# A change to a kernel

A Trainium2 kernel in Tile. Each change is traced through the code before it is run; then its result is given, and at the end why.

## The inputs

From the reference program:

~~~python
D_MODEL = 1024
BATCH = 1
SEQ = 512
DEPTH = 2
N_META = 16
Q_BLOCK = 128
GROUP_HEAD_DIM = 64
D_MIX = D_MODEL
ATTN_HEADS = 8
ATTN_HEAD_DIM = 64
D_ATTN = ATTN_HEADS * ATTN_HEAD_DIM
D_CONV = D_MIX // 4
D_SC = D_MIX - D_ATTN - D_CONV
CONV_KERNEL = 31
SC_KERNEL = 3
D_FF = 2816
FFN_KERNEL = 3
RMS_EPS = 1e-6
LN_EPS = 1e-5
IN_SPLITS = (D_ATTN, D_ATTN, D_ATTN, ATTN_HEADS,
             D_CONV, D_CONV,
             D_SC, D_SC, D_SC)
D_IN = sum(IN_SPLITS)
NEG_INF = -1e30
kernel_name = "hymba_style_fox_conformer_shortconv_hybrid"
_drawn_inputs = setup_inputs
def setup_inputs(seed: int = 0) -> dict:
    key = jax.random.key(seed)
    ks = jax.random.split(key, 20)
    f32 = jnp.float32
    def nrm(k, shape, scale):
        return jax.random.normal(k, shape, f32) * scale
    def gain(k, shape):
        return 1.0 + 0.05 * jax.random.normal(k, shape, f32)
    x = jax.random.normal(ks[0], (BATCH, SEQ, D_MODEL), f32)
    meta_tokens = nrm(ks[1], (N_META, D_MODEL), 1.0)
    col_scale = np.ones((D_IN,), np.float32)
    f0 = 3 * D_ATTN
    col_scale[f0:f0 + ATTN_HEADS] = 0.1
    w_in = nrm(ks[2], (DEPTH, D_MODEL, D_IN), D_MODEL ** -0.5) * jnp.asarray(col_scale)
    b_forget = jax.random.uniform(ks[3], (DEPTH, ATTN_HEADS), f32, 3.0, 6.0)
    return {
        "x": x,
        "meta_tokens": meta_tokens,
        "mix_pre_g": gain(ks[4], (DEPTH, D_MODEL)),
        "mix_post_g": gain(ks[5], (DEPTH, D_MODEL)),
        "w_in": w_in,
        "b_forget": b_forget,
        "a_dw_w": nrm(ks[6], (DEPTH, CONV_KERNEL, D_CONV), CONV_KERNEL ** -0.5),
        "a_dw_b": nrm(ks[7], (DEPTH, D_CONV), 0.02),
        "a_ln_g": gain(ks[8], (DEPTH, D_CONV)),
        "a_ln_b": nrm(ks[9], (DEPTH, D_CONV), 0.02),
        "a_pw_w": nrm(ks[10], (DEPTH, D_CONV, D_CONV), D_CONV ** -0.5),
        "sc_conv_w": nrm(ks[11], (DEPTH, SC_KERNEL, D_SC), SC_KERNEL ** -0.5),
        "head_g": gain(ks[12], (DEPTH, D_MIX)),
        "w_out": nrm(ks[13], (DEPTH, D_MIX, D_MODEL), D_MIX ** -0.5),
        "ffn_pre_g": gain(ks[14], (DEPTH, D_MODEL)),
        "ffn_post_g": gain(ks[15], (DEPTH, D_MODEL)),
        "ffn_w_up": nrm(ks[16], (DEPTH, D_MODEL, 2 * D_FF), D_MODEL ** -0.5),
        "ffn_conv_w": nrm(ks[17], (DEPTH, FFN_KERNEL, 2 * D_FF), FFN_KERNEL ** -0.5),
        "ffn_w_down": nrm(ks[18], (DEPTH, D_FF, D_MODEL), D_FF ** -0.5),
    }
def setup_inputs(seed=0):
    import zlib
    import numpy as np
    out = dict(_drawn_inputs(seed))
    spreads = {}
    factors = {'a_ln_b': 4.381}
    for name, (base, spread) in spreads.items():
        noise = np.random.default_rng([zlib.crc32(name.encode()), seed]).standard_normal(out[name].shape)
        drawn = base * np.exp(spread * noise) if base else spread * noise
        out[name] = __import__('jax').numpy.asarray(drawn.astype(out[name].dtype))
    for name, factor in factors.items():
        out[name] = (out[name] * factor).astype(out[name].dtype)
    return out
~~~

## The kernel

This version passes the check below. Parts that the changes do not touch are left out, as marked.

~~~python
from collections import deque
from contextlib import ExitStack
import concourse.bass as bass
import concourse.tile as tile
from concourse import mybir
from concourse._compat import with_exitstack
from concourse.masks import make_identity, make_upper_triangular
F32 = mybir.dt.float32
F32R = mybir.dt.float32r
BF16 = mybir.dt.bfloat16
AF = mybir.ActivationFunctionType
ALU = mybir.AluOpType
P = 128
D = 1024
KD = D // P
L = 528
N_META = 16
H = L // 2
# ... lines 19 to 21 left out
CK = 31
# ... lines 23 to 88 left out
def wide_ids(chunks):
    out = set(range(1, FIRST["ffn_w_down"]))
    for i, c in enumerate(chunks):
        if c[0] == "w_out" or (c[0] == "ffn_w_down" and c[2] + c[3] == NF):
# ... lines 93 to 95 left out
            if m == KD - 1:
                out.update(range(i + 2, i + 1 + FIRST[c[0]]))
# ... lines 98 to 103 left out
    def __init__(self, time=None):
        self.time = time
# ... lines 106 to 115 left out
        if self.open or any(u.time is None for u in self.users):
            return None
        return max((u.time for u in self.users), default=0.0)
class Ring:
    def __init__(self, bufs, taken=()):
        bufs = range(bufs) if isinstance(bufs, int) else bufs
        self.slots = deque(Slot() for _ in range(len(bufs) - len(taken)))
# ... lines 123 to 127 left out
        slot.buf = self.slots.popleft().buf
        self.slots.append(slot)
class When:
    def __init__(self, get):
        self.get = get
    @property
    def time(self):
        toks = self.get()
        return None if toks is None else Flow.ready(toks)
# ... lines 137 to 148 left out
class Flow:
# ... lines 150 to 159 left out
    def op(self, eng, us, fn, after=(), prio=1, lat=0.0, takes=()):
        tok = Tok()
        self.n += 1
        waits = list(after) + [Head(r) for r, _ in takes]
        self.pend.setdefault(eng, []).append((prio, self.n, us, fn, waits, tok, lat, self.now, takes))
        self.free.setdefault(eng, 0.0)
        return tok
    def mm(self, us):
        self.pe += us
        return Tok(self.pe + 0.17)
    def thread(self, gen, first=False):
        self.threads.insert(0 if first else len(self.threads), [gen, [Tok(self.pe)]])
    def grab(self, ring, slot=None):
# ... lines 173 to 189 left out
        return all(t[0] in self.lasting for t in self.threads) and all(o[0] >= 2 for ops in self.pend.values() for o in ops)
    def run(self, stop=None):
        while True:
# ... lines 193 to 216 left out
            if eng is not None:
                self.pend[eng].remove(o)
                _, _, us, fn, _, tok, lat, _, takes = o
# ... lines 220 to 222 left out
                self.free[eng] = start + us
                tok.time = start + us + lat
# ... lines 225 to 245 left out
def tile_hybrid_trunk(ctx: ExitStack, tc: tile.TileContext, xT, wflat, pv_d, out):
# ... lines 247 to 249 left out
    def T(pool, shape, dt, tag, bufs=None):
        uid[0] += 1
        kw = {} if bufs is None else {"bufs": bufs}
        return pool.tile(list(shape), dt, tag=tag, name=f"{tag}_{uid[0]}", **kw)
    const = ctx.enter_context(tc.tile_pool(name="const", bufs=1))
    keep = ctx.enter_context(tc.tile_pool(name="keep", bufs=1))
    wp = ctx.enter_context(tc.tile_pool(name="wp", bufs=3))
# ... lines 257 to 305 left out
    flow = Flow()
# ... lines 307 to 309 left out
    def half_sl(hf):
        return slice(H * hf, H * (hf + 1))
    def load_h(pool, src, prio=0):
        t = T(pool, [P, KD, L], F32, "h", 1)
        at = {(hf, k0): flow.op("sp", dma_us(2 * H), lambda k0=k0, hf=hf: nc.sync.dma_start(
            t[:, k0:k0 + 2, half_sl(hf)], src[:, k0:k0 + 2, half_sl(hf)]), prio=prio + 3 * hf, lat=dma_lat(2 * H))
# ... lines 316 to 337 left out
        return T(wx[0], [P, WCHUNK], F32R, tag) if i in wide else T(wp, [P, CHUNK], F32R, tag)
    def prep_one():
# ... lines 340 to 345 left out
        raw = T(wp, [P, CHUNK], F32, "raw", 3)
        nc.sync.dma_start(raw[:, :sz], wflat[offs[i]:offs[i] + P * sz].rearrange("(p s) -> p s", p=P))
        hi, lo = wtile(i, "whi"), wtile(i, "wlo")
        nc.scalar.copy(hi[:, :sz], raw[:, :sz])
# ... lines 350 to 358 left out
    def split_ahead():
# ... lines 360 to 363 left out
        raw = T(wp, [P, CHUNK], F32, "raw", 3)[:, :z - a]
        nc.sync.dma_start(raw, wflat[offs[i]:offs[i] + P * sz].rearrange("(p s) -> p s", p=P)[:, a:z])
        hi, lo = (T(wx[0], [P, WCHUNK], F32R, tag)[:, :z - a] for tag in ("whi", "wlo"))
        nc.scalar.copy(hi, raw)
# ... lines 368 to 381 left out
    def act(us, fn, *after, **kw):
        return flow.op("act", us, fn, after, **kw)
    def dve(us, fn, *after, **kw):
        return flow.op("dve", us, fn, after, **kw)
    def gp(us, fn, *after, **kw):
        return flow.op("pool", us, fn, after, **kw)
    def dma(out, in_, *after, **kw):
        return flow.op("sp", 0.35, lambda: nc.sync.dma_start(out, in_), after, **kw)
    class Early:
# ... lines 391 to 394 left out
        def begin(self, hf, i, *after):
# ... lines 396 to 398 left out
            flow.thread(self.steps(hf, i, after))
            flow.lasting.append(flow.threads[-1][0])
        def steps(self, hf, i, after):
            a, z = self.spans[hf]
            halves = (hf,) if a >= H * hf and z <= H * (hf + 1) else (0, 1)
            there = {k: When(lambda k=k: [t for h in halves for t in self.y_at[k, h]]
# ... lines 405 to 430 left out
        flow.now = flow.pe = max([flow.now, flow.pe] + list(flow.free.values()))
# ... lines 432 to 447 left out
    def plan_block(i, prio):
# ... lines 449 to 452 left out
        slot = Slot()
# ... lines 454 to 463 left out
        def high():
            box["hi"] = wtile(i, "whi")
            nc.scalar.copy(box["hi"][:, :sz], box["raw"][:, :sz])
        def low():
            lo = wtile(i, "wlo")
            nc.vector.tensor_sub(lo[:, :sz], box["raw"][:, :sz], box["hi"][:, :sz].bitcast(F32))
# ... lines 470 to 481 left out
        got = flow.op(queue, dma_us(sz), load, behind if queue == "wdma" else (), prio=prio, lat=dma_lat(sz), takes=[(raws, slot)])
        if queue == "sp":
            behind[:] = [got]
        a = act(act_us(sz), high, got, *fetched, prio=prio, takes=[(ring, b.slot)])
        filled[:] = [a]
        b.tok = dve(dve_us(sz), low, a, prio=prio)
# ... lines 488 to 509 left out
    class First:
# ... lines 511 to 514 left out
        def alone(self, hf, both, *ids):
            slots = [(yield from flow.grab(pring[0]["mm" if both else "s"], self.slot[hf, ids[0]]))]
            t = mmt(slots[0].buf) if both else psum[:, slots[0].buf]
            for j, i in enumerate(ids):
                self.ps[hf, i] = t[:, j, :self.n[hf]] if both else t[:, :self.n[hf]]
                yield [self.ws[i].tok]
                for k in range(KD):
                    yield [When(lambda: self.at.get((hf, k)))]
# ... lines 523 to 525 left out
        def steps(self, hf, *group):
# ... lines 527 to 538 left out
            for k in range(KD):
                yield [When(lambda: self.at.get((hf, k - k % 2)))]
# ... lines 541 to 548 left out
    class Norms:
# ... lines 550 to 559 left out
        def square(self, key, k, src, n, *after, prio=1):
            apart = self.alone.get(key, self.apart.get(key[0], 0))
            s = self.sums.setdefault(key, {"parts": {}})
            us = act_us(2 * n)
# ... lines 564 to 567 left out
            if k == 0:
                a = act(us, lambda: squares(lambda: T(self.pool, [P, 2, H], F32, "acc", 2)[:, :, :n]), *after,
                        prio=prio, takes=[(self.acc, slot)])
                s["acc"], s["at"] = box, a
            else:
                a = act(us, lambda: squares(lambda: self.c_tile(n)), *after, prio=prio, takes=[(self.c, slot)])
                if k < KD - 2 * apart:
                    s["at"] = dve(dve_us(2 * n), lambda: nc.vector.tensor_add(s["acc"]["c"], s["acc"]["c"], box["c"]),
                                  a, s["at"], prio=prio)
# ... lines 577 to 584 left out
            box, slot = {"tiles": (0,)}, Slot()
# ... lines 586 to 591 left out
        def factor(self, key, n, out=None):
# ... lines 593 to 597 left out
            for j in range(n_parts):
                yield [When(lambda: there(j))]
# ... lines 600 to 604 left out
                tiles = box.get("tiles", (0, 1))
# ... lines 606 to 611 left out
            us, vs = act_us(n), dve_us(n)
# ... lines 613 to 616 left out
            a = act(us, ln, tok, prio=-1, takes=[(self.rs, mine)])
            b = act(us, lambda: nc.scalar.activation(s["t"], s["t"], AF.Exp, scale=-0.5), a, prio=-1)
            c = act(us, lambda: nc.scalar.activation(s["r"], s["t"], AF.Square), b, prio=-1)
# ... lines 620 to 632 left out
    def pre_norm(norms, key, hg, hg_at, a, z, at, hf, prio):
# ... lines 634 to 636 left out
        def pair(k, prio):
# ... lines 638 to 641 left out
            c = act(act_us(2 * n), lambda: nc.scalar.copy(hi, y), f, prio=prio)
# ... lines 643 to 646 left out
    def post_norm(norms, key, nkey, h, h_at, a, z, yp, g, g_next, at, hf, prio, out_at, y_out, on_pe=()):
# ... lines 648 to 693 left out
        for k in on_pe:
# ... lines 695 to 698 left out
            out_at[hf, k] = act(act_us(2 * n), lambda k=k, t=t: nc.scalar.copy(h[:, k:k + 2, a:z], t),
# ... lines 700 to 704 left out
    class Front:
        def __init__(self, pool, first):
            self.pool, self.first, self.at = pool, first, {}
            self.conv, self.apads, self.sigs = [], [], []
            for j in range(2):
                self.sigs.append(T(pool, [P, L], F32, ("sccx", "cxp")[j]))
                apad = T(pool, [P, L + CK - 1], F32, "apad", 2)
                nc.gpsimd.memset(apad[:, :CK - 1], 0.0)
                self.apads.append(apad)
                self.conv.append(T(pool, [P, L], F32, "cacc", 2))
        def gated(self, hf, j, tok, rz=None, rz_at=None):
            first, us = self.first, act_us(H)
            sig = self.sigs[j][:, half_sl(hf)]
            gate, got = first.ps[hf, 2 * j], first.ps[hf, 2 * j + 1]
# ... lines 719 to 722 left out
            b = act(us, lambda: nc.scalar.activation(sig, src, AF.Exp, scale=-1.0), b)
            a = b if rz is None else a
            b = act(us, lambda: nc.scalar.activation(sig, sig, AF.Ln, bias=c_one), b)
            b = act(us, lambda: nc.scalar.activation(sig, sig, AF.Exp, scale=-1.0), b)
            if rz is not None:
                b = dve(dve_us(H), lambda: nc.vector.tensor_mul(sig, sig, rz), b, prio=0)
            self.at[hf, j] = d = dve(dve_us(H), lambda: nc.vector.tensor_mul(
                self.apads[j][:, CK - 1 + H * hf:CK - 1 + H * (hf + 1)], got, sig), b, prio=0)
            for i in range(2):
                first.slot[hf, 2 * j + i].close(a, d)
    def mixer(l, ypool, first, close_first, spans, front, rz0_at):
# ... lines 734 to 739 left out
        if not begun_front:
            front = Front(ms.enter_context(tc.tile_pool(name=f"mq{l}", bufs=1, reuse_waits="tile")), first)
        mq = front.pool
        mp = ms.enter_context(tc.tile_pool(name=f"mp{l}", bufs=1, reuse_waits="tile"))
# ... lines 744 to 746 left out
        conv, apads, gated_at, gated = front.conv, front.apads, front.at, front.gated
        def tap(j, i):
            src = apads[j][:, i:i + L]
            if i == 0:
                nc.vector.tensor_scalar(conv[j], in0=src, scalar1=col("a_dw_w", CK * j),
                                        scalar2=col("a_dw_b", j), op0=ALU.mult, op1=ALU.add)
            else:
                nc.vector.scalar_tensor_tensor(conv[j], in0=src, in1=conv[j], scalar=col("a_dw_w", CK * j + i),
                                               op0=ALU.mult, op1=ALU.add)
        taps = []
        def conv_taps():
            last = [gated_at[1, j] for j in range(2)]
            for i in range(CK):
                for j in range(2):
                    last[j] = dve(stt_us(L), lambda j=j, i=i: tap(j, i), last[j], prio=4 if i < CK - LATE else 0.5)
            taps.extend(last)
        def renorm(k):
            c = half_sl(0)
# ... lines 765 to 773 left out
            a = act(act_us(2 * H), lambda: nc.scalar.copy(hi, box["t"]), d, prio=1)
# ... lines 775 to 792 left out
        flow.thread(firsts())
        flow.run(lambda: not flow.threads)
        sc, sc_at = {}, {}
        def sc_c(j):
            t = sc[j] = T(mq, [P, L], F32, "sccx")
            def use(hf, ps, tok, rz=None):
                c = half_sl(hf)
# ... lines 800 to 802 left out
                    return [e]
                sc_at[j, "c", hf] = act(act_us(H), lambda: nc.scalar.copy(t[:, c], ps), tok)
                return [sc_at[j, "c", hf]]
            return use
        def sc_x(j):
            t = sc[j]
            cx = T(mq, [P, L + 2], F32, "cxp")
            nc.gpsimd.memset(cx[:, :2], 0.0)
            got = []
            def shift(i):
                if i == 2:
                    nc.vector.tensor_scalar(t, in0=cx[:, 2:], scalar1=col("sc_w", 3 * j + 2), scalar2=None, op0=ALU.mult)
                else:
                    nc.vector.scalar_tensor_tensor(t, in0=cx[:, i:i + L], scalar=col("sc_w", 3 * j + i), in1=t,
                                                   op0=ALU.mult, op1=ALU.add)
            def use(hf, ps, tok, rz=None):
                c = half_sl(hf)
                got.append(dve(dve_us(H), lambda: nc.vector.tensor_mul(cx[:, 2 + H * hf:2 + H * (hf + 1)], ps, t[:, c]),
                               tok, sc_at[j, "c", hf], prio=0))
                if hf:
                    d = got
                    for i in (2, 0, 1):
                        d = [dve(stt_us(L), lambda i=i: shift(i), *d, prio=3)]
                    sc_at[j, "x"] = d[0]
                return [got[-1]]
            return use
        def sc_b(j):
            t = sc[j]
            def use(hf, ps, tok):
                c = half_sl(hf)
                d = dve(dve_us(H), lambda: nc.vector.tensor_mul(t[:, c], ps, t[:, c]), tok, sc_at[j, "x"], prio=0)
                sc_at[j, "b", hf] = d
                if hf:
                    flow.thread(sc_norm(j), True)
                return [d]
            return use
        evacs = []
        for i, make in ((4, sc_c), (5, sc_x)):
            use = make(0)
            for hf in range(2):
                evacs += use(hf, first.ps[hf, i], first.tok[hf, 5], rz0 if hf == 0 else None)
        flow.run(lambda: all(t.time is not None for t in evacs + renormed + list(gated_at.values())))
        close_first()
        ap = ms.enter_context(tc.tile_pool(name=f"ap{l}", bufs=1, side="right", reuse_waits="tile"))
        banks = {"mm": Ring((0, 1)), "s1": Ring((3, 4)), "st": Ring((5, 6)), "acc": Ring((2, 7))}
        rings = {"p": Ring(NPT), "rs": Ring(2)}
        def bank(kind):
            slot = yield from flow.grab(banks[kind])
            return psum[:, slot.buf], slot
        def proj(use):
            blk = yield from flow_w()
            w = blk.w
            for hf in range(2):
                d, slot = yield from bank("mm")
                d = d[:, :H]
                for k in range(KD):
                    mm3({hf: d}, w, [k], u_rhs, start=k == 0, stop=k == KD - 1)
                    tok = flow.mm(3 * mm_us(H))
                    if k < KD - 1:
                        yield
                if hf:
                    blk.slot.close(tok)
                slot.close(*use(hf, d, tok))
                yield
        def ytiles(i):
            return (T(ypool, [P, L], F32R, f"yhi{i}"), T(ypool, [P, L], F32R, f"ylo{i}"))
        def rsq(x, slot, eps, tok, prio=1):
            mine = Slot()
            box = {}
            us = act_us(H)
            def ln():
                box["r"], box["t"] = (T(mp, [P, H], F32, f"rs_{i}", 2) for i in "rt")
                nc.scalar.activation(box["r"], x, AF.Ln, bias=c_eps[eps] if eps else 0.0)
            a = act(us, ln, tok, prio=prio, takes=[(rings["rs"], mine)])
            b = act(us, lambda: nc.scalar.activation(box["r"], box["r"], AF.Exp, scale=-0.5), a, prio=prio)
            c = act(us, lambda: nc.scalar.activation(box["t"], box["r"], AF.Square), b, prio=prio)
            d = dve(dve_us(H), lambda: nc.vector.scalar_tensor_tensor(
                box["t"], in0=x, scalar=eps, in1=box["t"], op0=ALU.add, op1=ALU.mult), c, prio=prio)
            slot.close(a, d)
            e = dve(dve_us(H), lambda: nc.vector.scalar_tensor_tensor(
# ... lines 883 to 889 stand in the diff
            box, mine, e = rsq(x, slot, eps, tok)
            f = dve(stt_us(H), lambda: nc.vector.scalar_tensor_tensor(
                yt[:, c], in0=yt[:, c], scalar=gcol("head_g", i), in1=box["t"], op0=ALU.mult, op1=ALU.mult), e)
            mine.close(f)
            g = act(act_us(H), lambda: nc.scalar.copy(yhi[:, c], yt[:, c]), f)
            d = dve(dve_us(H), lambda: nc.vector.tensor_sub(ylo[:, c], yt[:, c], yhi[:, c].bitcast(F32)), g)
            y_at[i, hf] = [g, d]
            return d
        def plain_head_norm(i, yt, sq, toks, waits=()):
            sqs = [act(act_us(H), lambda hf=hf: nc.scalar.activation(sq[:, half_sl(hf)], yt[:, half_sl(hf)], AF.Square),
                       toks[hf], *waits) for hf in range(2)]
            out = []
            for hf in range(2):
                yield [sqs[hf]]
                ps, slot = yield from bank("mm")
                nc.tensor.matmul(ps[:, :H], lhsT=bd, rhs=sq[:, half_sl(hf)], start=True, stop=True)
                out.append(head_norm(i, yt, hf, ps[:, :H], slot, RMS_EPS, flow.mm(4 * mm_us(H))))
                yield
            return out
        def sc_norm(j):
            sq = T(mq, [P, L + 2], F32, "cxp")[:, :L]
            yield from plain_head_norm(6 + j, sc[j], sq, [sc_at[j, "b", hf] for hf in range(2)])
            sc_done[j] = True
        sc_done = {}
        fx = T(ap, [P, 5, HEADS], F32, "fx")
        nc.gpsimd.memset(fx, 0.0)
        vals = T(ap, [P, 5, HEADS, DH], F32, "vals")
        nc.gpsimd.memset(vals[:, 4], 0.0)
        pw_place[0] = lambda: T(ap, [P, 1024], F32R, "pw")
        gt = T(ap, [P, 5, HEADS], F32, "gt")
        causal = T(ap, [P, 400], BF16, "causal")
        nc.gpsimd.memset(causal, 0.0)
        nc.gpsimd.affine_select(out=causal[:, 400 - P:], in_=causal[:, 400 - P:], compare_op=ALU.is_ge, fill=NEG, base=0,
                                pattern=[[-1, P]], channel_multiplier=1)
        kh = [[T(ap, [P, L], F32R, f"k{i}{p}") for p in range(2)] for i in range(4)]
        qh = [[T(ap, [P, L], F32R, f"q{i}{p}") for p in range(2)] for i in range(4)]
        def rows(hd):
            main = DH * (hd % 2)
            aux = DH - main
            return slice(main, main + DH), slice(aux, aux + DH), slice(aux + 32, aux + 33)
        for i in range(4):
            _, other, mrow = rows(i)
            aux = other.start
            mset(kh[i][0][other], 0.0)
            mset(kh[i][0][mrow], 1.0)
            mset(qh[i][0][aux:aux + 32], 1.0)
            mset(qh[i][0][aux + 32:aux + 64], 0.0)
        g_hl = [T(mp, [P, L], F32, "sq", 2)[:HEADS].bitcast(F32R) for _ in range(2)]
        pts = [T(ap, [P, P0[5]], F32, f"p{i}") for i in range(NPT)]
        for t in pts:
            nc.gpsimd.memset(t[:, P0[4]:], 0.0)
        v_at = {}
        def v_proj(j):
            blks = []
            for _ in range(2):
                blks.append((yield from flow_w()))
            wv = [b.w for b in blks]
            nw = wv[0][0].shape[-1]
            fs, vs = [], []
            def out(b, n, ps, tok):
                src = ps[:n, :256].rearrange("p (h d) -> p h d", d=DH)
                c = _COLS["b_forget"]
                a = act(act_us(256), lambda: nc.scalar.copy(vals[:n, b, 4 * j:4 * j + 4], src), tok)
                vs.append(a)
                if nw == 256:
                    return [a]
                fs.append(dve(0.2, lambda: nc.vector.tensor_add(fx[:n, b, :], ps[:n, 256:nw], pv[:n, c:c + HEADS]),
                              tok, prio=0))
                return [a, fs[-1]]
            for b in range(5):
                n = min(P, L - P * b)
                ps, slot = yield from bank("mm")
                for k in range(KD):
                    w = wv[k // 4]
                    for p, (wi, ui) in enumerate(((0, 0), (0, 1), (1, 0))):
                        nc.tensor.matmul(ps[:n, :nw],
                                         lhsT=(uhi, ulo)[ui][:, k, P * b:P * b + n],
                                         rhs=w[wi][:, k % 4, :],
                                         start=k == 0 and p == 0, stop=k == KD - 1 and p == 2)
                    tok = flow.mm(3 * mm_us(nw))
# ... lines 970 to 977 left out
            if nw > 256:
                flow.thread(forget_gate(fs), True)
        def forget_gate(toks):
# ... lines 981 to 1000 left out
            for b0, b1 in ((0, 3), (3, 5)):
# ... lines 1002 to 1008 left out
                a = act(act_us(w), lambda ps=ps, c=c, w=w: nc.scalar.copy(g_hl[0][:, c], ps[:HEADS, :w]),
# ... lines 1010 to 1026 left out
        def q_proj(j):
            free = [When(lambda hd=hd: st_at.get(hd)) for hd in (2 * j - 4, 2 * j - 3)] if j > 1 else [zero]
# ... lines 1029 to 1039 left out
            def use(hf, ps, tok):
                out = []
                for hd in (2 * j, 2 * j + 1):
                    c = half_sl(hf)
# ... lines 1044 to 1054 left out
        def k_proj(j):
            def high(hd, c, ps):
                main = rows(hd)[0]
                nc.scalar.copy(kh[hd % 4][0][main, c], ps[main])
# ... lines 1059 to 1062 left out
            def use(hf, ps, tok):
                out = []
                for hd in (2 * j, 2 * j + 1):
                    c = half_sl(hf)
# ... lines 1067 to 1083 left out
        def maxima():
            for hd in range(HEADS):
                yield [When(lambda: k_at.get(hd)), When(lambda: q_at[hd] if hd // 2 in k2_at else None),
                       When(lambda: gate_at.get(hd))] + ([When(lambda: begun.get(hd - 1))] if hd else [])
# ... lines 1088 to 1168 left out
        def weighing():
            flat = slice(N_META, L)
            for pr in range(HEADS // 2):
                pair = (2 * pr, 2 * pr + 1)
                yield [When(lambda: v_at.get(pr // 2))] + [When(lambda hd=hd: p_at.get((hd, "all"))) for hd in pair]
# ... lines 1174 to 1179 left out
                us = 0.18
                for b in range(5):
                    s0 = max(N_META, P * b)
                    val = lambda hd, b=b: vals[:, b, hd, :]
                    if b == 0:
                        both(z[:, :N_META], val, lambda hd: p_box[hd][:, :N_META], True, True)
                        us += 0.22
                    both(x[:, s0 - N_META:L - N_META], val,
                         lambda hd, b=b, s0=s0: p_box[hd][:, P0[b] + s0 - P * b:P0[b + 1]], b == 0, b == 4)
                    us += max(0.22, 4 * mm_us(L - s0))
# ... lines 1190 to 1194 left out
                us += 0.44 + 4 * mm_us(P - N_META) + 4 * mm_us(L - P)
                tok = flow.mm(us)
# ... lines 1197 to 1199 left out
                yt, sq = T(mp, [P, L], F32, "yta", 2), T(mp, [P, L], F32, "sq", 2)
                s2 = T(mp, [P, L], F32, "s2", 1)
                zq = T(mp, [P, 2 * N_META], F32, "zq", 2)
                waits = norm_at.get(pr - 2, [zero])
                w = L - N_META
                a = act(act_us(w), lambda: nc.scalar.activation(s2[:, flat], y[:, :w], AF.Square), tok, *s2_at, prio=0)
                c = act(act_us(w), lambda: nc.scalar.activation(sq[:, flat], x[:, :w], AF.Square), tok, *waits, prio=0)
                g = act(act_us(2 * N_META), lambda: nc.scalar.activation(zq, z[:, :2 * N_META], AF.Square), tok, prio=0)
                h0 = act(act_us(N_META), lambda: nc.scalar.copy(yt[:, :N_META], z[:, :N_META]), tok, *waits)
                h1 = act(act_us(w), lambda: nc.scalar.copy(yt[:, flat], x[:, :w]), tok, *waits)
                d0 = dve(0.19, lambda: nc.vector.tensor_add(sq[:, :N_META], zq[:, :N_META], zq[:, N_META:]), g, *waits, prio=0)
                d1 = dve(dve_us(w), lambda: nc.vector.tensor_add(sq[:, flat], sq[:, flat], s2[:, flat]), a, c, prio=0)
                y_slot.close(a)
                x_slot.close(c, h1)
                z_slot.close(g, h0)
                s2_at[:] = [d1]
                att[pr] = yt, sq
                acc_at[pr] = [h0, h1, d0, d1]
                yield
        s2_at = []
        def exponentials():
            for hd in range(HEADS):
                yield [When(lambda: max_at.get(hd)), When(lambda: q2_at.get(hd))]
                for b in range(5):
                    spans = [(0, N_META), (N_META, L)] if b == 0 else [(P * b, L)]
                    for s0, s1 in spans:
                        tok = yield from logits(hd, b, s0, s1)
                        begun[hd] = [tok]
                        if b == 4:
                            st_at[hd] = [tok]
                        yield
        def att_norms():
            for pr in range(HEADS // 2):
                yield [When(lambda: acc_at.get(pr))]
                yt, sq = att[pr]
                toks, out = [], []
                for hf in range(2):
                    ps, slot = yield from bank("s1")
                    nc.tensor.matmul(ps[:, :H], lhsT=bd, rhs=sq[:, half_sl(hf)], start=True, stop=True)
                    toks.append(flow.mm(4 * mm_us(H)))
                    out.append(head_norm(pr, yt, hf, ps[:, :H], slot, 0.0, toks[-1]))
                    yield
                norm_at[pr] = out + toks
        def conv_tail(blk):
            w = blk.w
            yield taps
            a2 = [ytiles(4), ytiles(5)]
            sq = [T(mq, [P, L + CK - 1], F32, "apad", 2) for _ in range(2)]
            us, vs = act_us(H), dve_us(H)
            at = {}
            for hf in range(2):
                c = half_sl(hf)
                ps, slot = yield from bank("mm")
                for j in range(2):
                    nc.tensor.matmul(ps[:, :H], lhsT=om_c, rhs=conv[j][:, c], start=j == 0, stop=j == 1)
                tok = flow.mm(8 * mm_us(H))
                subs = []
                for j in range(2):
                    subs.append(dve(vs, lambda j=j, ps=ps, c=c: nc.vector.tensor_sub(
                        conv[j][:, c], conv[j][:, c], ps[:, :H]), tok))
                    at[hf, j] = act(us, lambda j=j, c=c: nc.scalar.activation(sq[j][:, c], conv[j][:, c], AF.Square), subs[-1])
                slot.close(*subs)
                yield
            done = {}
            def silu(j, c, box, mine, e):
                n, s = conv[j][:, c], sq[j][:, c]
                f = dve(stt_us(H), lambda: nc.vector.scalar_tensor_tensor(
                    n, in0=n, scalar=gcol("a_ln_g", j), in1=box["t"], op0=ALU.mult, op1=ALU.mult), e)
                mine.use(f)
                f = dve(vs, lambda: nc.vector.tensor_scalar(n, in0=n, scalar1=col("a_ln_b", j), scalar2=None, op0=ALU.add), f)
                g = act(us, lambda: nc.scalar.activation(s, n, AF.Exp, scale=-1.0), f)
                g = act(us, lambda: nc.scalar.activation(s, s, AF.Ln, bias=c_one), g)
                g = act(us, lambda: nc.scalar.activation(s, s, AF.Exp, scale=-1.0), g)
                f = dve(vs, lambda: nc.vector.tensor_mul(n, n, s), g)
                g = act(us, lambda: nc.scalar.copy(a2[j][0][:, c], n), f)
                return dve(vs, lambda: nc.vector.tensor_sub(a2[j][1][:, c], n, a2[j][0][:, c].bitcast(F32)), g)
            for hf in range(2):
                c = half_sl(hf)
                yield [at[hf, 0], at[hf, 1]]
                ps, slot = yield from bank("mm")
                for j in range(2):
                    nc.tensor.matmul(ps[:, :H], lhsT=om_c, rhs=sq[j][:, c], start=j == 0, stop=j == 1)
                box, mine, e = rsq(ps[:, :H], slot, LN_EPS, flow.mm(8 * mm_us(H)))
# ... lines 1283 to 1306 stand in the diff
                    yield from v_proj(j)
                elif kind == "q":
                    yield from q_proj(j)
                elif kind == "k":
                    yield from k_proj(j)
                elif kind == "pw":
                    blk = yield from flow_w()
                    flow.thread(conv_tail(blk), True)
                else:
                    if j == 1 and kind == "sc_c":
                        yield [When(lambda: [zero] if 0 in sc_done else None)]
                    yield from proj({"sc_c": sc_c, "sc_x": sc_x, "sc_b": sc_b}[kind](j))
        over = set()
        def then(name, gen):
            yield from gen
            over.add(name)
            if over >= {"maxima", "fill"} and 0 not in early.t and name in ("maxima", "fill"):
                pair = list(banks["mm"].slots)
                banks["mm"].slots = banks["s1"].slots
                early.begin(0, PAIRS[0], *pair)
            if over == {"maxima", "fill", "exponentials"}:
                early.begin(1, PAIRS[1], *banks["st"].slots)
        for g in (then("maxima", maxima()), weighing(), att_norms(), then("exponentials", exponentials()),
                  then("fill", fill())):
            flow.thread(g)
        flow.run(lambda: len(over) == 3 and flow.settled())
        return y, y_at, early
    def finish(norms, h, h_at, spans, ks, rhs, y_at, yp, gpost, gpre, nsplit, first=None, rz=None, scaled=None,
               early=None):
        merge = rz is None
        ws = blocks_w(KD) if early is None else early.ws + blocks_w(KD - 2)
        if first is not None:
            first.ws = blocks_w(FIRST["ffn_w_down" if merge else "w_out"])
        n = [z - a for a, z in spans]
        out_at = {}
        def evac(m, hf, src, tok, slot):
            a, z = spans[hf]
            d = yp[:, m:m + 2, a:z]
            if merge:
                e = dve(dve_us(2 * n[hf]), lambda: nc.vector.tensor_add(d, d, src), tok, prio=0)
                slot.close(e)
                a = norms.square(("y", hf), m, d, n[hf], e, prio=0)
                y_out[hf, m] = [act(act_us(n[hf]) + 0.06, lambda i=i: nc.scalar.activation(
                    d[:, i, :], d[:, i, :], AF.Copy, scale=gpost[:, m + i:m + i + 1]), a, prio=0.6 * hf) for i in range(2)] if GA else []
                return
            es = [act(act_us(n[hf]) + 0.06, lambda i=i: nc.scalar.activation(
                d[:, i, :], src[:, i, :], AF.Copy, scale=gpost[:, m + i:m + i + 1]), tok, prio=0) for i in range(2)]
            slot.close(norms.square(("y", hf), m, src, n[hf], tok, prio=0), *es)
            y_out[hf, m] = es
        y_out = {}
        rz0_at = []
        alone = merge and first is None
        if alone:
            norms.alone["y", 1] = 1
        def evac_alone(m, i, src, tok):
            hf = 1
            a, z = spans[hf]
            d = yp[:, m + i, a:z]
            e = dve(dve_us(n[hf]), lambda: nc.vector.tensor_add(d, d, src), tok, prio=0)
            b = norms.square_alone(("y", hf), 1 + i, d, n[hf], e, prio=0)
            y_out.setdefault((hf, m), []).append(act(act_us(n[hf]) + 0.06, lambda: nc.scalar.activation(
                d, d, AF.Copy, scale=gpost[:, m + i:m + i + 1]), b, prio=0.6))
            return e
        def products():
            m1 = KD - nsplit
            for m0, z in [(m, m + 2) for m in range(0, m1, 2)] + [(m1, KD)]:
                for hf in range(2):
                    if m0 == 0 and early is not None:
                        yield [When(lambda: early.tok.get(hf))]
                        evac(0, hf, early.t[hf][:, :, :n[hf]], early.tok[hf][0], early.slot[hf])
                        continue
                    if m0 == 0:
                        if hf:
                            continue
                        slots = []
                        for _ in range(2):
                            slots.append((yield from flow.grab(pring[0]["mm"])))
                        t = [mmt(x.buf) for x in slots]
                        for group in (ks[:-1], ks[-1:]):
                            for h in range(2):
# ... lines 1387 to 1418 left out
        def ends(hf):
# ... lines 1420 to 1438 left out
        for hf in range(2):
            flow.thread(ends(hf))
        flow.thread(products())
        if first is not None:
            flow.thread(first_half(first, not merge))
# ... lines 1444 to 1465 left out
    ypool = ctx.enter_context(tc.tile_pool(name="yg", bufs=1))
# ... lines 1467 to 1469 left out
    front = Front(ms.enter_context(tc.tile_pool(name="mq0", bufs=1, reuse_waits="tile")), first)
    with tc.tile_pool(name="pre", bufs=2, reuse_waits="tile") as sp, tc.manual_schedule(engines=every):
# ... lines 1472 to 1492 left out
        for hf in range(2):
            for k in range(0, KD, 2):
                reads.setdefault((hf, k), []).append(
                    norms.square(("h", hf), k, h[:, k:k + 2, half_sl(hf)], H, h_at[hf, k], prio=0.3 + 0.3 * hf))
        def normed(hf, prio):
            c = half_sl(hf)
# ... lines 1499 to 1502 left out
            for k in range(0, KD, 2):
# ... lines 1504 to 1508 left out
                hi = act(act_us(2 * H), lambda k=k: nc.scalar.copy(uhi[:, k:k + 2, c], h[:, k:k + 2, c]), *f,
# ... lines 1510 to 1516 left out
        rz_at = When(lambda: [norms.sums["h", 0]["r_at"]] if "r_at" in norms.sums["h", 0] else None)
# ... lines 1518 to 1524 left out
        flow.thread(normed(0, 1.2))
        flow.thread(normed(1, 0.7))
        flow.thread(opening())
        flow.run(flow.settled)
        rz0_at = [norms.sums["h", 0]["r_at"]]
    for l in range(DEPTH):
# ... lines 1531 to 1546 left out
        with tc.tile_pool(name=f"fp{l}", bufs=2, reuse_waits="tile") as fp:
# ... lines 1548 to 1563 left out
            def scaled_half(hf, r_at):
                a, z = i_spans[hf]
                for i, t in enumerate(zs):
                    d = dve(dve_us(z - a), lambda i=i, t=t: nc.vector.tensor_mul(
                        t[:, off + a - i0:off + z - i0], first.ps[hf, i], rz[:, a:z]), r_at,
                        When(lambda i=i: [first.tok[hf, i]] if (hf, i) in first.tok else None), prio=hf)
# ... lines 1570 to 1592 left out
            def ffn_gate(f):
# ... lines 1594 to 1606 left out
                nc.scalar.copy(ghi, cs[0])
# ... lines 1608 to 1611 left out
            for part, nf in enumerate(PARTS):
# ... lines 1613 to 1626 left out
                if part < len(PARTS) - 1:
                    for m in range(KD):
# ... lines 1629 to 1636 left out
                        if part == 0:
                            nc.scalar.copy(d, src)
# ... lines 1639 to 1656 left out
def kernel(**inputs):
# ... lines 1658 to 1692 left out
    got = r.results[0]["out_0_dram"]
    return np.ascontiguousarray(got.transpose(2, 1, 0).reshape(1, L - N_META, D))
~~~

## The check

Each version is built for the chip and then run in the instruction-level simulator with its race detector on. The run must end, and the outputs must be finite and agree with the reference within bounds. A version can fail by a data race, a semaphore race, a deadlock, NaN or inf, wrong values, a read of memory that it has not written, or a refusal by the build. The simulator fills memory that was never written with NaN and refuses most reads of bytes that still belong to an earlier tile. Tile gives a tile its slot at its first write; tiles of one tag take their slots in the order in which the code first writes them, while other ready work may be reordered; a deadlock over slots is found when the kernel is built.

## Change 1, to the kernel above

~~~diff
--- before.py
+++ after.py
@@ -883,7 +883,7 @@
                 box["t"], in0=box["t"], scalar=3.0, in1=box["r"], op0=ALU.subtract, op1=ALU.mult), d, prio=prio)
             return box, mine, e
         def head_norm(i, yt, hf, x, slot, eps, tok):
-            if hf == 0:
+            if i not in y:
                 y[i] = ytiles(i)
             yhi, ylo = y[i]
             c = half_sl(hf)
@@ -1283,24 +1283,25 @@
                 done[hf] = [silu(j, c, box, mine, e) for j in range(2)]
                 mine.close()
                 yield
-            yts, got = [], {}
-            ends = done[0] + done[1]
-            for m in range(2):
-                yield ends
-                yt = T(mq, [P, L], F32, "cacc", 2)
-                for hf in range(2):
+            got = {}
+            for hf in range(2):
+                yield done[hf]
+                if not hf:
+                    yts = conv
+                    y.update({4 + m: a2[m] for m in range(2)})
+                    sqs = [t[:, :L] for t in sq]
+                    for m in range(2):
+                        flow.thread(plain_head_norm(4 + m, yts[m], sqs[m], [
+                            When(lambda m=m, h=h: [got[0, h], got[1, h]] if (1, h) in got else None) for h in range(2)]), True)
+                for m in range(2):
                     ps, slot = yield from bank("mm")
                     mm3({hf: ps[:, :H]}, w, range(2), lambda b, k, hf: a2[k][b][:, half_sl(hf)],
                         cols=slice(P * m, P * (m + 1)))
                     tok = flow.mm(6 * mm_us(H))
-                    got[m, hf] = act(us, lambda ps=ps, yt=yt, hf=hf: nc.scalar.copy(yt[:, half_sl(hf)], ps[:, :H]), tok)
+                    got[m, hf] = act(us, lambda ps=ps, m=m, hf=hf: nc.scalar.copy(yts[m][:, half_sl(hf)], ps[:, :H]), tok)
                     slot.close(got[m, hf])
                     yield
-                yts.append(yt)
             blk.slot.close(tok)
-            for m in range(2):
-                sq = T(mq, [P, L + CK - 1], F32, "apad", 2)[:, :L]
-                flow.thread(plain_head_norm(4 + m, yts[m], sq, [got[m, hf] for hf in range(2)]), True)
         def fill():
             for kind, j in mixer_steps()[2:]:
                 if kind == "v":
~~~

### Trace

1. The diff, hunk by hunk.
 - `head_norm`: the test `if hf == 0:` becomes `if i not in y:`. It touches `y` and tags `yhi{i}`/`ylo{i}` in `ypool`.
 - `conv_tail`: `yts` becomes `conv` instead of two new "cacc" tiles.
 - `y[4]` and `y[5]` are set to `a2[0]` and `a2[1]`.
 - `sqs` are `[:, :L]` views of the two existing "apad" tiles `sq`; two new "apad" allocations disappear.
 - The `plain_head_norm` threads start before the pointwise products, with `When` objects as tokens.
 - The loop nest turns from m-outer to hf-outer, and its wait goes from `done[0] + done[1]` to `done[hf]`.
 - "mm" banks (Ring 0, 1) serve as before.

2. `if i not in y`. For i = 0..3, `att_norms` calls `head_norm` with hf = 0 first, so the key is absent and `ytiles(i)` runs; at hf = 1 the key is present. For i = 6, 7, `sc_norm` goes through `plain_head_norm`, again hf = 0 first. For i = 4, 5 the key is already there through `y.update`, so `a2` is taken for both halves. `mixer` takes no `y` and returns one, which fits a dict per layer; the line creating it is left out. `weighing` has a local PSUM `y`, a different name in its own scope. `conv_tail` only calls `y.update` and never assigns `y`, so the closure dict is meant.

3. Does `conv[m][:, c]` still hold a needed value when `got[m, hf]` overwrites it? In half 0 (columns 0..263) the last readers of `n` in `silu` are `nc.scalar.copy(a2[j][0][:, c], n)` and the `tensor_sub` into `a2[j][1][:, c]`. `done[0]` holds the `tensor_sub` tokens for j = 0 and j = 1, each after its copy. `yield done[hf]` resumes only once those are emitted, the products follow, and the copy into `yts[m]` waits on `tok`. Half 1 of `conv` may still be inside `silu(…)`, but that works on columns 264..527 alone. The mean products over `conv[j][:, c]` for both halves were issued in the first loop. The taps write all 528 columns, and `yield taps` comes before everything. No old value is lost.

4. Does the square into `sqs[m]` clobber the `s` of `silu`? `sq[m][:, half 0]` is last read by `tensor_mul(n, n, s)`, which precedes `done[0]`; the variance product with `rhs=sq[j][:, c]` precedes `rsq`, hence `done` as well. The new square of half 0 waits on `got[0,0]` and `got[1,0]`, which come after `done[0]`. The square of half 1 waits on `got[0,1]`, `got[1,1]`, after `done[1]`. The columns do not mix: `sqs[m]` starts at column 0, and `half_sl` indexes it just as it indexed the whole tile. The shape [128, 528] fits in 558 columns, and both halves are written before their product reads them.

5. The most delicate reuse is `a2`. `head_norm(4, …, hf=0)` writes `yhi[:, c]`, which is `a2[0][0]` half 0, while every product with `k in range(2)` reads both `a2[0]` and `a2[1]`. If the write for m = 0 came out after the m = 0 products but before the m = 1 products, m = 1 would read normalised values. The tokens settle this: `[got[0, h], got[1, h]] if (1, h) in got else None`.
 By hand, h = 0: m = 0 product, `got[0,0]`, yield; `(1,0)` absent, so the square stays unready. m = 1 product, then `got[1,0]` is stored. Only after both copies are emitted can the squares come out; then `yield [sqs[0]]`, the `bd` product, `rsq`, `f`, and last the copy into `yhi`. All six half-0 matmuls per m are in the PE stream by then. At that point half 1 of `a2` is still to be read, and `head_norm` for hf = 0 writes only columns 0..263. For h = 1 the same holds with `(1,1)`. The order of emission is right, and Tile orders TensorE's reads against the later ScalarE and VectorE writes.

6. `When` as a token. `plain_head_norm` passes `toks[hf]` to `act(…, toks[hf], *waits)`, and `flow.op` puts it in `waits`; `scaled_half` passes a `When` in that same position. The class has a `time` property that gives None until `get` yields tokens, then `Flow.ready(toks)`. The lambdas bind m and h as defaults. `got` is not rebound after `got = {}`. Indexing `got[0, h]` is guarded by `(1, h)`, and `got[0, h]` is always stored first. The path `yield [sqs[hf]]` needs a token of its own, which is a `Tok`.

7. Can the early threads hang? They are put at the front of the thread list, before any product. Each queues two squares and then yields `[sqs[0]]`, holding no bank and no "rs" slot. `bank("mm")` is asked for only after the square is out. `conv_tail` takes a bank, multiplies, and closes it on `got`, which depends only on `tok`. So `got` never waits on a head norm. In the second trip (hf = 1), `yield done[1]` waits on `silu` ops that were queued in the first loop, with their `mine.close()` already called; they need no bank. A head norm of half 0 competes for the two "rs" slots, each freed by its own `f`. No cycle.

8. Pool slots. Two "cacc" and two "apad" tiles are held to the end with bufs = 2 and no third request remains, so no slot wait arises. The mixer first writes a "yhi4" tile once per layer rather than twice; layer 1's request waits on layer 0's readers, as bufs = 1 demands. Space shrinks or stays.

9. Removed waits. The old `ends` made half 0's products wait for half 1; step 3 shows that no data in half 0 needs it now that the copies go into `conv` itself. `blk.slot.close(tok)` still sits after the loops and takes the token of the last product, (m = 1, hf = 1), so the weights stay until their last read.

10. Operands and PSUM. ScalarE copies from PSUM fp32 to SBUF fp32. The `bd` product reads an fp32 "apad" view, the same dtype as before. `mm3` is complete within one resume, so no other thread interleaves in its bank. The Trainium skill says, on its PSUM page, that a group's start clears the has-written bits of its whole bank in the quadrants written; each group here has a bank to itself. `y_at[4, hf]` is set only by `head_norm`, so the output products that wait on it do not see the raw `a2`, despite `y[4]` existing early.

11. Weighing: no wrong order, no lost reader, no cycle. The riskiest access is the overwrite of `a2[m]` half h by `head_norm`, closed by the `When` that demands both `got[0, h]` and `got[1, h]`. What remains is the unseen code of `Early` and of `flow.run`. The forecast is that the version passes.

Verdict before the run: it passes the check (chance of passing: 90 in 100).

### Result

The version passed the check.

## Why change 1 passed

A near version deadlocked:

~~~text
DeadlockException: Deadlock detected!
Tile raw_316_2856 (needed by I-2857, InstDMACopy from kernel.py::460) is waiting for a slot of tag 'raw' of pool 'wp' (bufs=3); all of that tag's slots are held by raw_258_2319, raw_272_2473, raw_308_2793.
Tile yhi4_280_2577 (needed by I-2651, InstTensorCopy from kernel.py::894) is waiting for a slot of tag 'yhi4' of pool 'yg' (bufs=1); all of that tag's slots are held by yhi4_242_2228.
If the tiles on a line above must be live at the same time, raise bufs= for their tag or give some of them another tag.
  line 1690, in kernel: with tile.TileContext(nc, schedule_with_timeline_sim=True) as tc:
~~~

From that version to this one:

~~~diff
--- before.py
+++ after.py
@@ -884,5 +884,5 @@
             return box, mine, e
         def head_norm(i, yt, hf, x, slot, eps, tok):
-            if hf == 0:
+            if i not in y:
                 y[i] = ytiles(i)
             yhi, ylo = y[i]
@@ -1289,8 +1289,9 @@
                 if not hf:
                     yts = conv
+                    y.update({4 + m: a2[m] for m in range(2)})
                     sqs = [t[:, :L] for t in sq]
                     for m in range(2):
                         flow.thread(plain_head_norm(4 + m, yts[m], sqs[m], [
-                            When(lambda m=m, h=h: [got[m, h]] if (m, h) in got else None) for h in range(2)]), True)
+                            When(lambda m=m, h=h: [got[0, h], got[1, h]] if (1, h) in got else None) for h in range(2)]), True)
                 for m in range(2):
                     ps, slot = yield from bank("mm")
~~~

The delicate place is `yhi4` and `ylo4` (and the pair for 5): `a2` sits in single-buffer `ypool`, and head norms of half 0 can now start before half 1 of `a2` has been filled and multiplied.

The near version kept `if hf == 0: y[i] = ytiles(i)`, so the half-0 head norm asked for a second `yhi4` tile. The message shows it: `yhi4_280_2577`, needed by an `InstTensorCopy`, waits while `yhi4_242_2228` holds the tag's only slot (bufs=1). The holder is likely `a2[0][0]`, which later half-1 copies and products still use. Likely that work comes behind the blocked copy in engine order, so the slot is never released; the waiting `raw` load is likely a consequence.

`y.update({4 + m: a2[m] for m in range(2)})` with `if i not in y` removes the second request: the results overwrite `a2` itself. That makes the order of readers matter, since each m reads both `a2[0]` and `a2[1]`. The `When` that returns `[got[0, h], got[1, h]]` only once `(1, h)` is in `got` holds each square, and so the overwrite, until both products of that half are emitted. The old `(m, h)` token with this reuse is not run.

The old code asked for the second `yhi4` only after all products. The deciding rule, one slot per tag, comes from the message.

On a chip. No chip run of this version is shown, and a pass in the simulator leaves that open.

The trace in hindsight. Steps 5 and 8 decided it: in-place reuse guarded by both `got` entries, and `yhi4` requested once per layer by the mixer.

Step 7 has two false phrases. "So `got` never waits on a head norm": `bank("mm")` for half 1 can wait for one of the two banks held by a half-0 head norm until `slot.close(a, d)` in `rsq`. There is still no cycle, since that head norm needs only half-0 `got` entries. "queued in the first loop": the `silu` calls stand in the second `for hf` loop; the first does the means.

Step 8's "no third request remains, so no slot wait arises" is false for "apad": `Front` requests two tiles of that tag and `sq` in `conv_tail` two more, so with bufs = 2 the `sq` tiles need the slots of `apads`. That reuse is as before the change and comes after `yield taps`; what the change removes are the two requests after `sq`.

Step 2's claim about the local `y` in `weighing`, and the workings of `flow.run`, rest on left-out lines. The result settles these doubts for the simulator.

To carry over. When work is split by half so that a consumer starts earlier, check whether it requests a new tile of a single-buffer tag whose old tile the other half still needs. If it instead writes in place, check that its token covers every reader of that half.
